# A change to a kernel

A Trainium2 kernel in raw Bass. Each change is traced through the code before it is run; then its result is given, and at the end why.

## The inputs

From the reference program:

~~~python
D_MODEL = 2048
BATCH = 1
SEQ = 256
DEPTH = 1
D_MIX = D_MODEL
D_RNN = D_MIX // 2
RNN_BLOCKS = 16
RNN_BLOCK = D_RNN // RNN_BLOCKS
CONV_WIDTH = 4
LRU_C = 8.0
MLA_HEADS = 8
QK_NOPE = 128
QK_ROPE = 64
V_HEAD = 128
D_ATT = MLA_HEADS * V_HEAD
Q_LORA = 512
KV_LORA = 512
ROPE_THETA = 10000.0
Q_BLOCK = 128
EPS = 1e-6
IN_SPLITS = (D_RNN, D_RNN, Q_LORA, KV_LORA, QK_ROPE, D_ATT)
D_IN = D_RNN + D_RNN + Q_LORA + KV_LORA + QK_ROPE + D_ATT
ADA_SCALE = 0.5
DEPTH_2 = 2
CHUNK = 64
N_A_LAYERS = DEPTH_2 // 2
N_B_LAYERS = DEPTH_2 - N_A_LAYERS
HEAD_DIM = 128
A_HEADS = D_MODEL // (2 * HEAD_DIM)
A_QK_WIDTH = A_HEADS * 2 * HEAD_DIM
A_V_WIDTH = A_HEADS * 2 * HEAD_DIM
B_HEADS = D_MODEL // HEAD_DIM
B_WIDTH = B_HEADS * HEAD_DIM
ROT_DIM = HEAD_DIM // 4
ROPE_THETA_2 = 500000.0
D_FF = 256 * ((8 * D_MODEL // 3 + 255) // 256)
CONV_WIDTH_2 = 3
_drawn_inputs = setup_inputs
def setup_inputs(seed=0):
    out = dict(first_inputs(seed))
    for name, value in second_inputs(seed + 1).items():
        if name != "x":
            out[name + "_2"] = value
    return out
def setup_inputs(seed=0):
    import zlib
    import numpy as np
    out = dict(_drawn_inputs(seed))
    spreads = {}
    factors = {'conv_b': 4.911,
     'b_rg_a': 25.26,
     'b_rg_x': 8.0,
     'q_a_norm': 8.0,
     'kv_a_norm': 8.0,
     'q_norm_nope': 8.0,
     'q_norm_rope': 8.0,
     'k_norm_nope': 8.0,
     'k_norm_rope': 8.0,
     'ffn_norm_g_2': 3.305,
     'a_q_norm_g_2': 3.837,
     'a_k_norm_g_2': 4.109,
     'a_lambda_k2_2': 44.482,
     'a_subln_g_2': 3.412,
     'kv_norm_g_2': 16.426,
     'ffn_conv_b_2': 8.0}
    for name, (base, spread) in spreads.items():
        noise = np.random.default_rng([zlib.crc32(name.encode()), seed]).standard_normal(out[name].shape)
        drawn = base * np.exp(spread * noise) if base else spread * noise
        out[name] = __import__('jax').numpy.asarray(drawn.astype(out[name].dtype))
    for name, factor in factors.items():
        out[name] = (out[name] * factor).astype(out[name].dtype)
    return out
~~~

## The kernel

This version passes the check below. Parts that the changes do not touch are left out, as marked.

~~~python
from contextlib import ExitStack, contextmanager
import numpy as np
import concourse.bass as bass
from concourse import mybir
F32 = mybir.dt.float32
F32R = mybir.dt.float32r
BF16 = mybir.dt.bfloat16
I32 = mybir.dt.int32
ALU = mybir.AluOpType
ACT = mybir.ActivationFunctionType
AX_X = mybir.AxisListType.X
LN_EXP = "natural_log_exp_and_others"
P = 128
TOK = 256
# ... lines 15 to 17 left out
LORA = 512
LT = LORA // P
# ... lines 20 to 42 left out
UK = 4
RING = 4
# ... lines 45 to 48 left out
GATE_COLS = 1024
GATE_LOADS = KT * D // GATE_COLS
LORA_COLS = 2 * LORA + 2 * ROPE
U_PAIRS = [("nope", g) for g in range(4)] + [("rope", g) for g in range(2)] \
    + [("knope", g) for g in range(4)] + [("v", g) for g in range(4)]
N_U, N_GA = len(U_PAIRS), 16
# ... lines 55 to 57 left out
GR_AT = U_AT + N_U
# ... lines 59 to 63 left out
    _lora = _n < XR_AT and not any(q <= _n < q + 8 for q in QUARTER_AT)
    _size = LORA_COLS if _lora else UK * 256
    if _at + _size > ONE_SPACE:
        _at = 0
    ONE_SPAN.append((_at, _at + _size))
    _at += _size
LOW_PLACES, HIGH_PLACES = [5, 6, 0, 1, 2], [7, 4, 3]
HIGH_SPAN = [None] * GR_AT
for _n in range(ONE_UNITS - GR_AT):
    for _spans, _place in ((ONE_SPAN, LOW_PLACES[(_n + 2) % 5]), (HIGH_SPAN, HIGH_PLACES[_n % 3])):
        _spans.append((_place * UK * 256, (_place + 1) * UK * 256))
def users_of(span, n):
    return [m + 1 for m in range(n) for used in (ONE_SPAN[m], HIGH_SPAN[m])
# ... lines 77 to 83 stand in the diff
GA_BANK = [0, 2, 0, 2]
OUT_ORDER = [0, 2, 1, 3]
GR_READ = [4, 4, 3, 3]
GA_READ = [5, 4, 6, 5]
XR, GR, QC, KVC, KR, GA = 0, 1024, 2048, 2560, 3072, 3136
VEC_ROWS = [("c", 16), ("b_ada", 48), ("conv_w", 32), ("conv_b", 8), ("b_rg_a", 8), ("b_rg_x", 8),
            ("lru_lambda", 8),
            ("q_a_norm", 4), ("kv_a_norm", 4), ("q_norm_nope", 1), ("k_norm_nope", 1),
            ("q_norm_rope", 1), ("k_norm_rope", 1), ("attn_norm_g_2", 32), ("ffn_norm_g_2", 32),
            ("a_q_norm_g_2", 1), ("a_k_norm_g_2", 1), ("a_lambda_q1_2", 1), ("a_lambda_k1_2", 1),
            ("a_lambda_q2_2", 1), ("a_lambda_k2_2", 1), ("a_subln_g_2", 2), ("kv_norm_g_2", 16)]
VEC = {}
_at = 0
# ... lines 97 to 126 left out
class Tally:
    def __init__(self, sem):
        self.sem, self.n, self.turn, self.per = sem, 0, None, 0
    def now(self):
        return self.n if self.turn is None else self.turn * self.per + self.n
    def next(self, k=1):
        self.n += k
        return self.sem, self.now()
    def one(self):
        self.n += 1
        return self.sem, 1
SEMAPHORES = [
# ... lines 139 to 147 left out
class Tallies:
    def __init__(self, sems):
        (self.const_in, self.vec_in, self.x_in, self.pos_in, self.rgw_in,
# ... lines 151 to 159 left out
         self.stream_turned, self.stream_rows, self.rows_summed, self.rows_out, *slots) = [Tally(s) for s in sems]
        self.raw_in, self.unit_split = slots[:RING], slots[RING:]
        self.all = [self.const_in, self.vec_in, self.x_in, self.pos_in, self.rgw_in,
# ... lines 163 to 171 left out
                    self.stream_turned, self.stream_rows, self.rows_summed, self.rows_out, *slots]
    @contextmanager
    def turns(self, eng, count, **per):
        names = SEMAPHORES + [f"{name}{s}" for name in ("raw_in", "unit_split") for s in range(RING)]
        with eng.Fori(0, count) as i:
            start = [t.n for t in self.all]
            for t, name in zip(self.all, names):
                t.turn, t.per = i, per.get(name, 0)
            yield i
            moved = {name: t.n - n for name, t, n in zip(names, self.all, start) if t.n != n}
            assert moved == {k: v for k, v in per.items() if v}, f"a turn moves {moved}"
            for t, n in zip(self.all, start):
                t.n, t.turn = n + t.per * count, None
def splits(units):
    return {f"unit_split{s}": units // RING for s in range(RING)}
FIRST_SEMAPHORES = (
# ... lines 188 to 194 stand in the diff
    def __init__(self, sems):
        (self.zeroed, self.ada_used, self.mod_ready, self.mod_read, self.xm_ready, self.half_out, self.half_added, self.lora_read, self.w1_used,
# ... lines 197 to 203 stand in the diff
def ada_on_tensor(n):
    return n % KT >= ADA_SHARED.get(n // KT, KT)
def ada_taken(n):
    mine = ada_on_tensor(n)
    return sum(1 for m in range(n + 1) if ada_on_tensor(m) == mine)
N_VECTORS = len(VEC_ROWS) - 1 + 2 + 3 + 1
FIRST_PACK = 6
RES_STAGES = 6
UNIT = 64
FIRST_SLOT = 0
WEIGHTS_STEP, TILES_STEP, MOVING_SHIFT = 0, 64, 16
HALF_PAIR = 2 * UK * 256 + 52
WEIGHTS_SHIFT = 4
SLOT_PAIR = -(-2 * HALF_PAIR // 64) * 64
UNITS = 32 + 96 + 32 + 2 * (2 * 88 + 2 * 48) + 96 + 32
def vector_loads(t):
    for name, rows in VEC_ROWS[1:]:
        at = VEC[name]
# ... lines 222 to 228 left out
        elif len(src.shape) == 1:
# ... lines 230 to 240 left out
def program(nc, t, out, consts):
    ctx = ExitStack()
    with ctx:
        sems = [ctx.enter_context(nc.semaphore(n)) for n in SEMAPHORES]
        sems += [ctx.enter_context(nc.semaphore(f"{name}{s}")) for name in ("raw_in", "unit_split") for s in range(RING)]
        first_sems = [ctx.enter_context(nc.semaphore(n)) for n in FIRST_SEMAPHORES]
        def flat(tile):
            return tile.rearrange("p a b -> p (a b)")
        def sb(name, shape, dt=F32):
            return ctx.enter_context(nc.sbuf_tensor(name, [P, *shape], dt))
# ... lines 251 to 255 left out
        xm_high = nc.alloc_sbuf_tensor_at("xm_high", [P, KT, TOK], F32R, offset=nc.sbuf_base - KT * TOK * 4)
        h_kept = nc.dram_tensor("h_kept", (P, KT, TOK), F32, kind="Internal").ap()
# ... lines 258 to 261 left out
        w1 = nc.alloc_sbuf_tensor_at("w1", [P, ONE_SPACE], F32, offset=w1_at)
        w1_split = nc.alloc_sbuf_tensor_at("w1_split", [P, ONE_SPACE], F32R, offset=w1_at)
# ... lines 264 to 277 left out
        LR = nc.alloc_sbuf_tensor_at("LR", [P, 2, 2, 3 * P], F32R, offset=nc.sbuf_base - 4 * TOK * 4)
        S_high = nc.alloc_sbuf_tensor_at("S_high", [P, UK, 256], F32R, offset=nc.sbuf_base - 4 * TOK * 4)
# ... lines 280 to 294 left out
        xm = nc.alloc_sbuf_tensor_at("xm", [P, KT, TOK], F32, offset=xs_at)
        xm_low = nc.alloc_sbuf_tensor_at("xm_low", [P, KT, TOK], F32R, offset=xs_at)
        half = nc.alloc_sbuf_tensor_at("half", [P, KT, TOK], F32, offset=xs_at + KT * TOK * 4)
        gate_sum = [None, nc.alloc_sbuf_tensor_at("gate_sum1", [P, GATE_COLS], F32, offset=xs_at + KT * TOK * 4)]
        ys = moving_tiles(nc.alloc_sbuf_tensor_at("ys", [P, GROUP * 2 * TOK + 2 * MOVING_SHIFT // 4], F32R, offset=base), GROUP)
        class Overlay:
            def __init__(self, prefix, start):
                self.prefix, self.at = prefix, start
            def __call__(self, name, shape, dt=F32):
# ... lines 304 to 307 left out
                return nc.alloc_sbuf_tensor_at(self.prefix + name, [P, *shape], dt, offset=where)
        tail = base + 16 * 2 * TOK * 4 + 2 * MOVING_SHIFT
        aring = nc.alloc_sbuf_tensor_at("aring", [P, ADA_RING, 1024], F32, offset=base)
        qx = nc.alloc_sbuf_tensor_at("qx", [P, LT, TOK], F32, offset=base)
        kvx = nc.alloc_sbuf_tensor_at("kvx", [P, LT, TOK], F32, offset=base + LT * TOK * 4)
        xc = nc.alloc_sbuf_tensor_at("xc", [P, 4, 2, TOK], F32, offset=base + 8 * TOK * 4)
        ri = nc.alloc_sbuf_tensor_at("ri", [P, 4, 2, 2 * TOK], F32, offset=base + 16 * TOK * 4)
        ri_high = nc.alloc_sbuf_tensor_at("ri_high", [P, 4, UK, 256], F32R, offset=base + 16 * TOK * 4)
        o = Overlay("pro_", tail)
        xrow = o("xrow", [2, D])
        ada = o("ada", [2 * D])
        packs = o("packs", [PACKS, P])
        o = Overlay("one_", tail)
# ... lines 321 to 326 stand in the diff
        qn, kn = o("qn", [8, TOK]), o("kn", [8, TOK])
        v1 = o("v", [2, HEADS * V_DIM])
        qpe = o("qpe", [4, TOK])
        ssq = sb("ssq", [2, TOK])
        rx, rxT = sb("rx", [TOK]), sb("rxT", [2])
        kpe = sb("kpe", [TOK])
        cos1, sin1 = sb("cos1", [TOK]), sb("sin1", [TOK])
        ones_r = sb("ones_r", [P], F32R)
        tri_r = sb("tri_r", [P], F32R)
        o = Overlay("two_", tail)
        qA, kA, vA = o("q", [2, TOK]), o("k", [2, TOK]), o("v", [2, TOK])
        pA, wA, wTA = o("p", [2, 3 * P]), o("w", [3 * P]), o("wT", [3 * P])
        oA = o("o", [2, TOK])
        qturn, kturn = o("qturn", [2, TOK]), o("kturn", [2, TOK])
        o = Overlay("three_", tail)
        LB = [o(f"L{e}", [3 * P]) for e in range(2)]
        AB = [o(f"A{e}", [3 * P]) for e in range(2)]
# ... lines 344 to 359 left out
        def const(n, rows=P, cols=P):
            return cst[0:rows, n * P:n * P + cols]
# ... lines 362 to 368 left out
        def high_tiles(n):
            if n < U_AT:
                return ri_high[:, n - XR_AT, :, :]
            if n == U_AT:
                return S_high[:, :, :]
            if n < U_AT + N_UQ:
# ... lines 375 to 387 left out
        def _(sp):
            T = Tallies(sems)
# ... lines 390 to 400 left out
            def tiles(w, row, cols, rows=UK):
                return w[row:row + rows * P, cols].rearrange("(k p) n -> p k n", p=P)
            def whole(slot):
                return slot.rearrange("p (k n) -> p k n", k=UK)
            def pair(w, cols, blocks=KT, row=0):
                for k in range(0, blocks, UK):
                    n = min(UK, blocks - k)
                    load((lambda slot, n=n: slot[:, 0:n * 256].rearrange("p (k n) -> p k n", k=n),
                          tiles(w, row + k * P, cols, n)))
# ... lines 410 to 414 left out
            def ada_load(part, r):
# ... lines 416 to 418 left out
                if n >= ADA_RING:
                    m = n - ADA_RING
                    sp.wait_ge((F.ada_product if ada_on_tensor(m) else F.ada_used).sem, ada_taken(m))
# ... lines 422 to 439 left out
            def gate_load():
# ... lines 441 to 444 left out
                r, c = n % KT, 2 * D + (n // KT) * GATE_COLS
                sp.dma_start(raw[:, n % RING, :], w_ada[r * P:(r + 1) * P, c:c + GATE_COLS])\
# ... lines 447 to 477 left out
                ada_load(4, r)
                if r % 2 == 0:
                    quarter_load(r // 2, 1)
            for k in range(8, 12):
                lora_load(k)
            for i in range(8):
                quarter_load(i, 2)
                for r in range(4 * i, 4 * i + 4):
                    ada_load(5 + r // KT, r % KT)
            for k in range(12, KT):
                lora_load(k)
            for _ in range(RING):
# ... lines 490 to 496 stand in the diff
                    w = t["w_uq"][0].rearrange("(k p) (h e) -> p k h e", p=P, e=NOPE + ROPE)
                else:
                    w = t["w_ukv"][0].rearrange("(k p) (h e) -> p k h e", p=P, e=NOPE + V_DIM)
                per, e0, e1 = {"nope": (2, 0, NOPE), "rope": (4, NOPE, NOPE + ROPE), "knope": (2, 0, NOPE),
# ... lines 501 to 507 stand in the diff
            for i in range(4):
                quarter_load(4 + i, 3)
                for _ in range((4, 4, 4, 1)[i]):
                    gate_load()
            for n in range(N_GA):
                pair_load(GA + 256 * (n // 4), n % 4)
                if n < 5:
                    gate_load()
            assert gate_loads[0] == GATE_LOADS
            def output_product(w, row=0, blocks=KT):
                per = 2 * -(-blocks // UK)
                with T.turns(sp, 4, **splits(per)) as i:
# ... lines 520 to 530 left out
            for n in range(8):
                cols = slice(n * 256, (n + 1) * 256)
                for u in OUT_ORDER:
                    load((whole, tiles(w_out, u * UK * P, cols)))
                if n == 0:
                    for u in range(4):
                        tiles_back = slice(u * UK, (u + 1) * UK)
                        sp.wait_ge(F.w1_used.sem, ONE_UNITS - 3 + u)
                        sp.dma_start(h[:, tiles_back, :], h_kept[:, tiles_back, :]).then_inc(F.h_back.sem, 16)
            def ffn(layer):
                up = t["ffn_w_up_2"][layer]
                for g in range(2):
                    with T.turns(sp, GROUP // 2, **splits(2 * UK)) as i:
                        for e in range(2):
                            for k in range(0, KT, UK):
                                load(*((lambda slot, z=z: whole(slot)[:, :, z * P:(z + 1) * P],
# ... lines 547 to 572 left out
        def _(pe):
            T = Tallies(sems)
# ... lines 575 to 584 left out
            def unit_product(a, right, k0, blocks, before=None, tokens_out=False):
# ... lines 586 to 588 left out
                for k in range(k0, min(k0 + UK, blocks)):
# ... lines 590 to 592 left out
                    high, low = both_halves[:, 0, :], both_halves[:, 1, :]
                    x, first, last = right(k), k == 0, k == blocks - 1
                    for j in range(2):
                        cols = slice(j * P, j * P + P)
                        if tokens_out:
                            wide = (a[:, j, :], x[:, cols], both_halves)
                            short = (a[:, j, 0:256], x[:, 256 + j * P:256 + j * P + P], high)
                        else:
                            wide = (a[:, j, :], high[:, cols], x)
                            short = (a[:, j, 0:256], low[:, cols], x[:, 0:TOK])
# ... lines 603 to 611 left out
            def rows_pair(right, blocks, after):
                a = next_acc()
                for n, k0 in enumerate(range(0, blocks, UK)):
# ... lines 615 to 619 left out
                    for k, j in [(k, j) for j in range(2) for k in here] if final else [(k, j) for k in here for j in range(2)]:
                        high, low = [half_of(part, s)[:, (k - k0) * 256:(k - k0 + 1) * 256] for part in range(2)]
                        x_high, x_low = [right(k)[:, part * TOK + j * P:part * TOK + (j + 1) * P] for part in range(2)]
                        out, last = a[:, j, 0:256], k == blocks - 1
                        pe.matmul(out, x_high, high, start=k == 0, stop=False)
                        pe.matmul(out, x_high, low, start=False, stop=False)
                        mm = pe.matmul(out, x_low, high, start=False, stop=last)
# ... lines 627 to 672 left out
            def mod_columns(part):
                pe.wait_ge(F.ada_used.sem, ada_taken(KT * part + ADA_SHARED.get(part, KT) - 1))
# ... lines 675 to 687 left out
            def ada_products(part):
                out = (scores, sums)[part]
                for r in range(ADA_SHARED[part], KT):
# ... lines 691 to 696 left out
                    mm.then_inc(F.ada_product.sem, 1)
# ... lines 698 to 700 left out
            def lora(k):
                w = lora_rows(one_unit())
                pe.wait_ge(F.xm_ready.sem, k + 1)
                for c in range(2 * LT):
# ... lines 705 to 707 left out
                mm.then_inc(F.w1_used.sem, 1)
            def two_tiles(out, right, k0, tokens_out=False, after=None):
                w = unit_tiles(one_unit())
                for j in range(2):
                    for k in range(UK):
                        x = right[:, k0 + k, :]
                        here = (x[:, j * P:(j + 1) * P], w[:, k, :]) if tokens_out else (w[:, k, j * P:(j + 1) * P], x)
                        mm = pe.matmul(out(j), *here, start=k == 0, stop=k == UK - 1)
                mm.then_inc(F.w1_used.sem, 1)
            def split_unit():
                n = one_units[0]
                one_units[0] += 1
# ... lines 720 to 733 stand in the diff
                x_high, x_low = xm_high[:, k0 + k, :], xm_low[:, k0 + k, :]
                pe.matmul(out, high[:, k, cols], x_high, start=first, stop=False)
                pe.matmul(out, high[:, k, cols], x_low, start=False, stop=False)
                return pe.matmul(out, low[:, k, cols], x_high, start=False, stop=last)
            def halves(b):
                return lambda j: b[:, j * TOK:(j + 1) * TOK]
            def quarter(q, columns=()):
                for i in range(8):
                    n = 8 * q + i
                    if n == 0:
                        pe.wait_ge(*F.turned_read.next())
                    if 2 <= n <= 9:
# ... lines 746 to 780 left out
            def lora_sums(what):
# ... lines 782 to 788 left out
                for c in range(1 if what == "kr" else LT):
                    mm = pe.matmul(mixed[:, 0:TOK], m, squares[c // 2][:, c % 2, :], start=c == 0,
                                   stop=what == "kr" or c == LT - 1)
                mm.then_inc(F.sums_ready.sem, 1)
            def head_sums(n):
# ... lines 794 to 798 left out
                pe.matmul(sums[:, :], m, flat(sq[n % 2][:, :, :]), start=True, stop=True).then_inc(F.sums_ready.sem, 1)
# ... lines 800 to 804 left out
            for read in F.bank_read:
                read.n = 1
            last_read = {b: (F.bank_read[b].sem, 1) for b in range(4)}
            def take(*banks, read=None):
                for b in banks:
                    pe.wait_ge(*last_read[b])
                read = read or F.bank_read[banks[0]].next()
# ... lines 812 to 814 left out
            def latent_scores(hd):
                pe.wait_ge(*F.scores_read.next())
                r = ROPE * (hd % 2)
                for m in range(2):
                    q, w = slice(m * P, m * P + P), P * (m + 1)
                    at = m * P
                    pe.matmul(scores[:, at:at + w], qn[:, hd, q], kn[:, hd, 0:w], start=True, stop=False)
                    pe.matmul(scores[:, at:at + w], qpe[r:r + ROPE, hd // 2, q], kpe[r:r + ROPE, 0:w], start=False, stop=False)
                    mm = pe.matmul(scores[:, at + w - P:at + w], identb[:, :], causalb[:, :], start=False, stop=True)
                mm.then_inc(F.scores_ready.sem, 1)
            def latent_turn(hd):
                pe.wait_ge(*T.weights_ready.next())
                pe.wait_ge(*F.turned_read.next())
                for k in range(3):
                    mm = pe.transpose(turned[:, k * P:k * P + P], p1[hd % 2][:, k * P:k * P + P], ident)
# ... lines 830 to 851 left out
            def gate_sums(step):
# ... lines 853 to 855 left out
                n = GATE_COLS // P
# ... lines 857 to 861 left out
            for i in range(4):
                out = halves((turned, sums)[i] if i < 2 else take(XR_BANK[i]))
                high, low = split_unit()
                for j in range(2):
                    for k in range(UK):
                        cols, x = slice(j * P, (j + 1) * P), xm_high[:, 3 * UK + k, :]
                        pe.matmul(out(j), high[:, k, cols], x, start=j == 0 and k == 0, stop=False)
                        pe.matmul(out(j), low[:, k, cols], x, start=False, stop=False)
                if i == 0:
                    pe.wait_ge(F.last_lows.sem, 1)
                for j in range(2):
                    for k in range(UK):
                        mm = pe.matmul(out(j), high[:, k, j * P:(j + 1) * P], xm_low[:, 3 * UK + k, :], start=False,
                                       stop=j == 1 and k == UK - 1)
                mm.then_inc(F.w1_used.sem, 1)
                if i < 3:
                    lora_sums(("q", "kv", "kr")[i])
            rope_turn(kpe[:, :], 1, 0)
            for n, (what, g) in enumerate(U_PAIRS):
                if what == "v" and g == 0:
                    pe.wait_ge(T.rgw_in.sem, 64)
                if g == 0:
                    pe.wait_ge(F.bank_read[1 if what in ("nope", "rope") else 3].sem, 1)
# ... lines 885 to 892 stand in the diff
                    head_sums(n - 1)
                if n >= 2 and U_PAIRS[n - 2][0] == "rope":
                    rope_turn(flat(qpe[:, 2 * (n - 6):2 * (n - 6) + 2, :]), n, n - 5)
                if what == "v":
                    recurrent_gates(g)
            def attention(slot):
                at = slot - 2
                if at % 2 == 0 and 0 <= at < 16:
                    latent_scores(at // 2)
                if at % 2 == 0 and 2 <= at < 18:
                    latent_turn(at // 2 - 1)
                if at >= 5 and (at - 5) % 4 == 0:
# ... lines 905 to 911 stand in the diff
                out = halves(take(GR_BANK[i]))
                high, low = split_unit()
                for j in range(2):
                    for k in range(UK):
                        mm = three_products(out(j), high, low, j, k, 3 * UK, k == 0, k == UK - 1)
                mm.then_inc(F.w1_used.sem, 1)
                attention(i)
            for g in range(4):
                b = GA_BANK[g]
                take(b, b + 1)
                for u in range(4):
                    high, low = split_unit()
                    for k in range(UK):
                        for j in range(2):
                            mm = three_products(bank(b + j)[:, 0:TOK], high, low, j, k, u * UK, u == 0 and k == 0,
# ... lines 927 to 1045 left out
            def diff_sums(n):
                pe.wait_ge(*T.sq_ready.next())
                sums_bank()
                pe.matmul(sums[:, :], ones[:, :], flat(sq[n][:, :, :]), start=True, stop=True).then_inc(T.sums_ready.sem, 1)
# ... lines 1050 to 1177 left out
        def _(act):
            T = Tallies(sems)
# ... lines 1180 to 1182 left out
            def hi(n=1):
                for _ in range(n):
# ... lines 1185 to 1191 left out
                    f(half_of(0, s), raw[:, s, :], ACT.Copy)\
                        .then_inc(T.hi_ready.sem, 1)
            def split(to):
                act.wait_ge(*T.split_me.next())
                f(to[0], to[1], ACT.Copy).then_inc(T.hi_out.sem, 1)
            def root(width, n, to=None):
                act.wait_ge(*T.sums_ready.next())
                r = flat(rs[:, :, :])[:, 0:width] if to is None else to
# ... lines 1200 to 1218 left out
            for g in range(KT // 2):
# ... lines 1220 to 1223 left out
                f(flat(sq[g % 2][:, :, :]), here[:, :], ACT.Square).then_inc(F.sq_ready.sem, 1)
                f(flat(h[:, 2 * g:2 * g + 2, :]), here[:, :], ACT.Copy).then_inc(*read.one())
# ... lines 1226 to 1231 left out
            def columns(first, last):
                act.wait_ge(*F.turned_ready.next())
                for n, k in enumerate(range(first, last)):
                    r = PACK_ROWS[k]
                    w = f(vcol[:, k * P:k * P + r], turned[:, n * P:n * P + r], ACT.Copy)
# ... lines 1237 to 1246 left out
            for i in range(8):
                act.wait_ge(F.w1_used.sem, QUARTER_AT[0] + i + 1)
                f(flat(half[:, 2 * i:2 * i + 2, :]), (turned, sums)[i % 2][:, :], ACT.Copy).then_inc(F.half_out.sem, 1)
# ... lines 1250 to 1256 left out
            act.dma_start(h_kept, h[:, :, :]).then_inc(F.h_kept.sem, 16)
            act.wait_ge(F.h_kept.sem, 16)
            act.wait_ge(F.xm_ready.sem, KT)
            for u in range(4):
                f(xm_high[:, u * UK:(u + 1) * UK, :], xm[:, u * UK:(u + 1) * UK, :], ACT.Copy).then_inc(F.high_ready.sem, 1)
            high_units = [XR_AT]
            def high(count=1):
                for _ in range(count):
# ... lines 1265 to 1268 left out
                    f(high_tiles(n), unit_tiles(n), ACT.Copy).then_inc(F.high_out.sem, 1)
            high(4)
            act.wait_ge(F.w1_used.sem, XR_AT)
            for p in range(2):
                w = f(flat(sq[p][:, :, :]), bank(p), ACT.Square)
            w.then_inc(F.sq_ready.sem, 1)
            for p in range(2):
                w = f(flat(S[p][:, :, :]), bank(2 + p), ACT.Square)
# ... lines 1277 to 1279 left out
            for n, to, read in ((LORA, roots[0], F.lora_read), (LORA, roots[1], F.lora_read), (ROPE, roots[2], F.lora_read)):
                act.wait_ge(*F.sums_ready.next())
                root_of(mixed[:, 0:TOK], n, to, read, F.rs_ready)
                if to is roots[0]:
                    act.wait_ge(F.bank_read[1].sem, 1)
                    act.wait_ge(F.w1_used.sem, XR_AT + 1)
                    f(flat(qx_high[:, :, :]), flat(qx[:, :, :]), ACT.Copy).then_inc(F.latent_high.sem, 1)
                if to is roots[1]:
                    high(2)
            high(2)
            F.sums_read.n += 1
            def head_root(n):
                act.wait_ge(*F.sums_ready.next())
                if n == 0:
                    act.wait_ge(F.bank_read[3].sem, 1)
                else:
                    act.wait_ge(F.heads_out.sem, 1 + n)
                root_of(sums[:, :], ROPE if U_PAIRS[n][0] == "rope" else NOPE, flat(rs[:, :, :]), F.sums_read, F.rs_ready)
# ... lines 1298 to 1304 left out
                    w.then_inc(*read.one())
            for n, (what, g) in enumerate(U_PAIRS):
                if 0 <= n - 1 and U_PAIRS[n - 1][0] != "v":
                    head_root(n - 1)
                if what == "v" and g == 0:
                    act.preload_act_table(ACT.Sigmoid)
                if n == N_U - 1:
                    high(2)
                if what == "v" and g:
                    gates(g - 1)
                act.wait_ge(F.w1_used.sem, U_AT + n + 1)
                if what != "v":
                    f(flat(sq[n % 2][:, :, :]), bank(U_BANK[n]), ACT.Square).then_inc(F.sq_ready.sem, 1)
# ... lines 1318 to 1326 stand in the diff
            one_minus = (sq[0], sq[1], rs, tmp[1])
            act.wait_ge(F.scores_read.sem, F.scores_read.now())
            act.wait_ge(F.turned_read.sem, 12)
            for it in range(4):
                for e in range(2):
                    c = 2 * it + e
                    w = f(one_minus[it][:, e, :], ri[:, it, e, 0:TOK], ACT.Tanh, scale=sp8[:, 0, c:c + 1])
            w.then_inc(*T.act_step.one())
            high()
            act.preload_act_table_set(LN_EXP)
            act.wait_ge(T.act_step.sem, T.act_step.now())
            for it in range(4):
                for e in range(2):
# ... lines 1340 to 1342 left out
            high()
# ... lines 1344 to 1352 left out
            def latent_turned(hd):
                act.wait_ge(*F.turned_ready.next())
                f(pT1[hd % 2][:, :], turned[:, 0:3 * P], ACT.Copy).then_inc(*F.turned_read.one())
            def att_split(it):
                act.wait_ge(F.mixed_read.sem, 4 + it)
                f(ys[:, 8 + 2 * it:10 + 2 * it, 0:TOK], tmp[0][:, :, :], ACT.Copy).then_inc(T.hi_out.sem, 1)
            def rnn_split(it):
                split((ys[:, 2 * it:2 * it + 2, 0:TOK], S[1][:, :, :]))
            def att_gate(g):
                act.wait_ge(F.w1_used.sem, GA_AT + 4 * (g + 1))
                f(S[0][:, :, :], acc[GA_BANK[g] // 2][:, :, 0:TOK], ACT.Silu).then_inc(F.bank_read[GA_BANK[g]].sem, 1)
            def rnn_gate(i):
                act.wait_ge(F.bank_read[GR_BANK[i]].sem, GR_READ[i])
                here = half[:, 8 + 2 * i:10 + 2 * i, :]
                f(here, here, ACT.Silu).then_inc(T.for_dve.sem, 1)
            for hd in range(8):
                it = hd // 2
                if hd % 2 == 0 and it >= 2:
                    rnn_split(it - 2)
                    att_split(it - 2)
                if hd:
                    latent_turned(hd - 1)
                if hd in (0, 7):
                    high()
                weights(p1[hd % 2], hd % 2, SM1, F.scores_ready, F.scores_read)
                if hd % 2 == 0:
# ... lines 1379 to 1382 left out
                elif it:
                    if it < 3:
                        high()
# ... lines 1386 to 1392 left out
                if hd < 7:
                    high(1 if hd in (0, 3, 5) else 2)
# ... lines 1395 to 1406 left out
            def turned_to(to, width=3 * P):
                act.wait_ge(*T.turned_ready.next())
                f(to, turned[:, 0:width], ACT.Copy).then_inc(*T.turned_read.one())
            def residual_product(units=8, squares=True, stored=False, ahead=0, table=True, woven=False):
                def store(e, at, before):
                    act.wait_ge((T.store0, T.store1)[e].sem, before)
                    turned_to(flat(ob[e][:, :, :]), 2 * TOK)
# ... lines 1414 to 1416 left out
                def two_pairs(first, i=None, final=False):
                    for e in range(2):
# ... lines 1419 to 1429 left out
                        if final and e == 0:
                            act.wait_ge(T.stream_turned.sem, 1)
                            f(flat(fin[1][:, :, :]), mixed[:, :], ACT.Copy).then_inc(T.stream_rows.sem, 1)
# ... lines 1433 to 1556 left out
            def stick_high(e):
                act.wait_ge(*T.breaks_ready.next())
                f(LR[:, e, 0, :], LB[e][:, :], ACT.Copy).then_inc(T.breaks_high.sem, 1)
# ... lines 1560 to 1611 left out
        def _(dve):
            T = Tallies(sems)
            F = FirstBlock(first_sems)
            pairs = [0]
            tt, ts, stt = dve.tensor_tensor, dve.tensor_scalar, dve.scalar_tensor_tensor
# ... lines 1617 to 1621 left out
            def split_units(count=1):
                for _ in range(count):
# ... lines 1624 to 1626 left out
                    tt(half_of(1, s), raw[:, s, :], half_of(0, s), ALU.subtract).then_inc(T.unit_split[s].sem, 1)
            def evac(out_tiles, tiles=2, units=4, by=None, split=0):
# ... lines 1629 to 1635 left out
                if by == "rows":
                    tt(out_tiles, out_tiles, both(rx), ALU.mult).then_inc(*T.acc_read.one())
# ... lines 1638 to 1649 left out
            def lo(to, src):
                dve.wait_ge(*T.hi_out.next())
                tt(to[:, :, TOK:2 * TOK], src, to[:, :, 0:TOK], ALU.subtract).then_inc(*T.lo_out.one())
# ... lines 1653 to 1687 left out
            def modulated(part):
# ... lines 1689 to 1697 left out
                tt(*here, ALU.add).then_inc(*F.mod_read.one())
# ... lines 1699 to 1707 left out
            def normed_tiles(g):
                two_tiles = slice(2 * g, 2 * g + 2)
                step(tt(xm[:, two_tiles, :], h[:, two_tiles, :], rs[:, 0, :].unsqueeze(1).to_broadcast([P, 2, TOK]), ALU.mult))
# ... lines 1711 to 1721 left out
            def quarter_out(q, i):
                dve.wait_ge(F.w1_used.sem, QUARTER_AT[q] + i + 1)
                here = half[:, 2 * i:2 * i + 2, :]
                tt(here, two((turned, sums)[i % 2]), here, ALU.add).then_inc(F.half_added.sem, 1)
# ... lines 1726 to 1729 left out
            tt(small[:, 0:1], col("a_lambda_q1_2"), col("a_lambda_k1_2"), ALU.mult)
            tt(small[:, 1:2], col("a_lambda_q2_2"), col("a_lambda_k2_2"), ALU.mult).then_inc(*T.cols_ready.one())
# ... lines 1732 to 1746 left out
            step(ts(turns_of[:, :, :], turns_of[:, :, :], ROUND, ROUND, ALU.add, ALU.subtract))
# ... lines 1748 to 1776 left out
            step(tt(s_, e_, p_, ALU.mult))
            ada_rows(3, 2, 3)
            own()
            step(tt(s2, s_, s_, ALU.mult))
# ... lines 1781 to 1801 left out
            step(tt(small[:, 4:5], small[:, 3:4], small[:, 2:3], ALU.subtract))
# ... lines 1803 to 1820 left out
            def rotate(x, m, turned_x, cos, sin, ready, read):
                dve.wait_ge(*ready.next())
                tt(m, turned_x, sin, ALU.mult).then_inc(*read.one())
                step(tt(x, x, cos, ALU.mult))
                own()
                return tt(x, x, m, ALU.add)
            def lora_out(what):
                dve.wait_ge(F.rs_ready.sem, 2 if what == "q" else 3)
                for k in range(LT):
                    p = k // 2 + (0 if what == "q" else 2)
                    w = stt((qx if what == "q" else kvx)[:, k, :], bank(p)[:, (k % 2) * TOK:(k % 2 + 1) * TOK],
                            col(what + "_a_norm", k), rs[:, 0 if what == "q" else 1, :], ALU.mult, ALU.mult)
                    if k % 2:
                        w.then_inc(*F.bank_read[p].one())
# ... lines 1835 to 1840 left out
            def rnn_in(it):
                dve.wait_ge(F.w1_used.sem, XR_AT + it + 1)
                out = (turned[:, :], sums[:, :], bank(0), bank(1))[it]
                read = (F.turned_read, F.sums_read, F.bank_read[0], F.bank_read[1])[it]
# ... lines 1845 to 1847 left out
                tt(here, out.rearrange("p (a b) -> p a b", a=2), here, ALU.add).then_inc(*read.one())
                branch_added.append(read.now())
            def conv(it):
                dve.wait_ge((F.turned_read, F.sums_read, F.bank_read[0], F.bank_read[1])[it].sem, branch_added[it])
# ... lines 1852 to 1875 left out
            def gate_row(count=1):
                for _ in range(count):
                    next_row()
# ... lines 1879 to 1891 left out
            def xm_lows(u):
                tiles = slice(u * UK, (u + 1) * UK)
                dve.wait_ge(F.high_ready.sem, u + 1)
                return tt(xm_low[:, tiles, :], xm[:, tiles, :], xm_high[:, tiles, :], ALU.subtract)
            low_units = [XR_AT]
            def low(count=1):
                for _ in range(count):
                    n = low_units[0]
                    low_units[0] += 1
                    dve.wait_ge(F.high_out.sem, n - XR_AT + 1 - (N_U - N_UQ if n >= GR_AT else 0))
                    tt(low_tiles(n), unit_tiles(n), high_tiles(n), ALU.subtract).then_inc(F.low_out.sem, 1)
            gate_row(4)
            for u in range(3):
                xm_lows(u)
# ... lines 1906 to 1912 stand in the diff
            tt(flat(qx_low[:, :, :]), flat(qx[:, :, :]), flat(qx_high[:, :, :]), ALU.subtract).then_inc(F.latent_low.sem, 1)
            lora_out("kv")
            low()
            rope_key()
            low()
            for it in range(1, 4):
                rnn_in(it)
            low()
            dve.wait_ge(T.table_ready.sem, 4)
            step(rotate(kpe[:, :], tmp[0][:, 0, :], mixed[:, 0:TOK], cos1[:, :], sin1[:, :], F.mixed_ready, F.mixed_read))
            conv(0)
# ... lines 1924 to 1936 stand in the diff
                    rope_out(U_PAIRS[n - 2][1])
            def maxima(e, scale, scores_ready):
                dve.wait_ge(*scores_ready.next())
                for m in range(2):
                    w = dve.tensor_reduce(small[:, 32 + 2 * e + m:33 + 2 * e + m],
                                          scores[:, m * P:m * P + (m + 1) * P], axis=AX_X, op=ALU.max)
                step(w)
                own()
                ts(small[:, 24 + 2 * e:26 + 2 * e], small[:, 32 + 2 * e:34 + 2 * e], -scale, None, ALU.mult)\
                    .then_inc(*T.max_ready.one())
            def latent_weights(hd):
                e = hd % 2
                dve.wait_ge(*F.scores_read.next())
# ... lines 1950 to 1956 left out
            def rnn_squares(it):
# ... lines 1958 to 1960 left out
                step(tt(a2[:, :, :], a, a, ALU.mult))
# ... lines 1962 to 1965 left out
                step(tt(ix, ix, xc[:, it, :, :], ALU.mult))
            def rnn_scan(it):
# ... lines 1968 to 1970 left out
                step(tt(ix, ix, one_minus[it][:, :, :], ALU.mult))
# ... lines 1972 to 1976 left out
            def att_out(g):
                dve.wait_ge(F.bank_read[GA_BANK[g]].sem, GA_READ[g])
                dve.wait_ge(*F.mixed_ready.next())
                tt(tmp[0][:, :, :], two(mixed), S[0][:, :, :], ALU.mult).then_inc(*F.mixed_read.one())
            def att_lo(it):
                lo(ys[:, 8 + 2 * it:10 + 2 * it, :], tmp[0][:, :, :])
            def rnn_gate(i):
                dve.wait_ge(F.w1_used.sem, GR_AT + i + 1)
                here = half[:, 8 + 2 * i:10 + 2 * i, :]
                tt(here, two(bank(GR_BANK[i])), here, ALU.add).then_inc(F.bank_read[GR_BANK[i]].sem, 1)
            def rnn_out(i):
                dve.wait_ge(*T.for_dve.next())
                own()
                tt(S[1][:, :, :], xc[:, i, :, :], half[:, 8 + 2 * i:10 + 2 * i, :], ALU.mult).then_inc(*T.split_me.one())
            def rnn_lo(i):
                own(T.split_me)
                lo(ys[:, 2 * i:2 * i + 2, :], S[1][:, :, :])
# ... lines 1994 to 1999 stand in the diff
                maxima(hd % 2, SM1, F.scores_ready)
                if hd == 0:
                    rnn_gate(3)
                if hd % 2 == 0 and it >= 2:
                    rnn_lo(it - 2)
                    att_lo(it - 2)
                if hd % 2 == 0:
                    if it >= 2:
                        own(T.lo_out)
                    rnn_squares(it)
                else:
                    rnn_scan(it)
                latent_weights(hd)
                if hd % 2 and it:
                    low()
                    rnn_out(it - 1)
                    att_out(it - 1)
                    if hd < 7:
# ... lines 2018 to 2024 stand in the diff
            att_lo(2)
            own(T.lo_out)
            rnn_out(3)
            split_units(1)
            rnn_lo(3)
            dve.wait_ge(T.gate_summed.sem, 2)
            tt(mod[:, 2 * KT:3 * KT], sums[:, 0:KT], vcol[:, VEC["b_ada"] + 2 * KT:VEC["b_ada"] + 3 * KT], ALU.add)\
                .then_inc(F.sums_read.sem, 1)
            att_out(3)
            split_units(1)
            att_lo(3)
            def residual_product(blocks=KT, gain=None, stored=False, gated=False, first_splits=4, woven=False):
                units = -(-blocks // UK)
                def rows_of_last_pair():
# ... lines 2039 to 2042 left out
                    for m in range(2):
                        dve.wait_ge(T.rows_summed.sem, m + 1)
                        tt(ob[1][:, m, :], a[:, m, 0:256], fin[1][:, m, :], ALU.add).then_inc(T.rows_out.sem, 1)
                def two_pairs(first, i=None, final=False):
                    for e in range(2):
# ... lines 2048 to 2062 left out
                        else:
                            w = tt(fin[e][:, :, :] if stored else h[:, tiles, :], h[:, tiles, :], S[e][:, :, :], ALU.add)
                        w.then_inc(*T.res_ready.one())
                        if gain is not None:
# ... lines 2067 to 2073 left out
                            else:
                                w = tt(ssq[:, :, :], ssq[:, :, :], sq[e][:, :, :], ALU.add)
# ... lines 2076 to 2085 left out
            dve.wait_ge(F.h_back.sem, 4 * 16)
# ... lines 2087 to 2091 left out
            def head_turn(x, turned_x):
                here, m = x[0:ROT, :, :], tmp[1][0:ROT, :, :]
                dve.wait_ge(*T.turn_in.next(32))
                tt(m, turned_x[0:ROT, :, :], both(sinA)[0:ROT, :, :], ALU.mult)
                step(tt(here, here, both(cosA)[0:ROT, :, :], ALU.mult))
                own()
                tt(here, here, m, ALU.add).then_inc(*T.heads_out.one())
# ... lines 2099 to 2112 left out
            def diff_out(turn=None, last=False):
# ... lines 2114 to 2120 left out
                tt(sq[0][:, 0, :], sq[0][:, 0, :], sq[0][:, 1, :], ALU.add).then_inc(*T.out_squares.one())
# ... lines 2122 to 2180 left out
            def ffn(layer):
# ... lines 2182 to 2185 left out
                def pair_of_tiles(g, ds, e):
# ... lines 2187 to 2197 left out
                    tt(tmp[e][:, 0, :], UG[e][:, 0, 2:2 + TOK], cv[e][:, :], ALU.mult).then_inc(*T.split_me.one())
# ... lines 2199 to 2238 left out
            def stick_breaks(e, bank_read):
# ... lines 2240 to 2246 left out
                tt(ends(a), ends(z), twice(C_CAP), ALU.min)
                dve.tensor_copy(a[:, P:TOK], z[:, P:TOK]).then_inc(*bank_read.one())
                own()
                tt(ends(l), ends(l), twice(C_STRICT), ALU.mult).then_inc(T.breaks_ready.sem, 1)
            def stick_low(e):
                dve.wait_ge(*T.breaks_high.next())
                tt(LR[:, e, 1, :], LB[e][:, :], LR[:, e, 0, :], ALU.subtract).then_inc(*T.weights_ready.one())
            def stick_logs(e):
                dve.wait_ge(*T.mixed_ready.next())
                tt(AB[e][:, :], AB[e][:, :], mixed[:, 0:3 * P], ALU.subtract).then_inc(*T.mixed_read.one())
# ... lines 2257 to 2265 left out
            def two_query_pairs(first, i=None):
                for e in range(2):
# ... lines 2268 to 2273 left out
                    if live:
                        dve.tensor_copy(vcur[:, :, :], vB[:, :, before:before + 256] if first else
                                        vB[:, :, bass.ds(i * 512 + before, 256)])
                        for k, bank_read in enumerate((T.scores_read, T.turned_read)):
# ... lines 2278 to 2280 left out
                            stick_breaks(k, bank_read)
# ... lines 2282 to 2300 left out
            for k, bank_read in enumerate((T.scores_read, T.turned_read)):
# ... lines 2302 to 2304 left out
                stick_breaks(k, bank_read)
# ... lines 2306 to 2331 left out
~~~

## The check

Each version is built for the chip and then run in the instruction-level simulator with its race detector on. The run must end, and the outputs must be finite and agree with the reference within bounds. A version can fail by a data race, a semaphore race, a deadlock, NaN or inf, wrong values, a read of memory that it has not written, or a refusal by the build. The simulator fills memory that was never written with NaN and refuses most reads of bytes that still belong to an earlier tile.

## Change 1, to the kernel above

~~~diff
--- before.py
+++ after.py
@@ -77,7 +77,7 @@
             if used and used[0] < span[1] and span[0] < used[1]]
 ONE_FREE = [max(users_of(ONE_SPAN[n], n) + [n - ONE_RING + 1, 0]) for n in range(ONE_UNITS)]
 HIGH_FREE = [max(users_of(HIGH_SPAN[n], n)) if n >= GR_AT else 0 for n in range(ONE_UNITS)]
-N_UQ = 6
+N_UQ = 10
 for _n in range(U_AT + 1, U_AT + N_UQ):
     HIGH_FREE[_n] = XR_AT + 1 + _n - U_AT if _n < U_AT + 4 else _n - 2
 XR_BANK, U_BANK, GR_BANK = [None, None, 0, 1], [(n + 2) % 4 for n in range(N_U)], [0, 1, 2, 3]
@@ -188,7 +188,7 @@
     ["zeroed", "ada_used", "mod_ready", "mod_read", "xm_ready", "half_out", "half_added", "lora_read", "w1_used",
      "one_turned_ready", "one_turned_read", "one_sums_ready", "one_sums_read", "one_sq_ready", "one_rs_ready",
      "one_scores_ready", "one_scores_read", "one_mixed_ready", "one_mixed_read", "one_heads_out", "rgw_zeroed", "pack_in",
-     "ada_product", "high_ready", "high_out", "low_out", "h_kept", "h_back", "last_lows", "latent_high", "latent_low"]
+     "ada_product", "high_ready", "high_out", "low_out", "h_kept", "h_back", "last_lows", "latent_high", "latent_low", "kv_high", "kv_low"]
     + [f"ada_in{s}" for s in range(ADA_RING)] + [f"w1_in{s}" for s in range(ONE_RING)]
     + [f"bank_read{b}" for b in range(4)] + [f"gate_in{s}" for s in range(RING)])
 class FirstBlock:
@@ -197,7 +197,7 @@
          self.turned_ready, self.turned_read, self.sums_ready, self.sums_read, self.sq_ready, self.rs_ready,
          self.scores_ready, self.scores_read, self.mixed_ready, self.mixed_read, self.heads_out, self.rgw_zeroed,
          self.pack_in, self.ada_product, self.high_ready, self.high_out, self.low_out,
-         self.h_kept, self.h_back, self.last_lows, self.latent_high, self.latent_low, *slots) = [Tally(s) for s in sems]
+         self.h_kept, self.h_back, self.last_lows, self.latent_high, self.latent_low, self.kv_high, self.kv_low, *slots) = [Tally(s) for s in sems]
         self.ada_in, slots = slots[:ADA_RING], slots[ADA_RING:]
         self.w1_in, slots = slots[:ONE_RING], slots[ONE_RING:]
         self.bank_read, self.gate_in = slots[:4], slots[4:]
@@ -321,6 +321,8 @@
         rgw = o("rgw", [2, 8, P])
         gate_sum[0] = nc.alloc_sbuf_tensor_at("gate_sum0", [P, GATE_COLS], F32, offset=o.at)
         qx_high = nc.alloc_sbuf_tensor_at("qx_high", [P, LT, TOK], F32R, offset=base + 16 * TOK * 4)
+        kvx_high = nc.alloc_sbuf_tensor_at("kvx_high", [P, LT, TOK], F32R, offset=o.at + GATE_COLS * 4)
+        kvx_low = S_high
         qx_low = nc.alloc_sbuf_tensor_at("qx_low", [P, LT, TOK], F32R, offset=base)
         p1 = [o(f"p{e}", [3 * P]) for e in range(2)]
         pT1 = [o(f"pT{e}", [3 * P]) for e in range(2)]
@@ -490,7 +492,7 @@
                 gate_load()
             for i in range(4):
                 quarter_load(i, 3)
-                if i in (1, 2):
+                if i in (1, 2, 3):
                     gate_load()
             for n, (what, g) in enumerate(U_PAIRS):
                 if what in ("nope", "rope"):
@@ -501,7 +503,7 @@
                              "v": (2, NOPE, NOPE + V_DIM)}[what]
                 one_load(*((lambda n, j=j: unit_tiles(n)[:, :, j * (256 // per):(j + 1) * (256 // per)],
                             w[:, :, per * g + j, e0:e1]) for j in range(per)))
-                if n in (3, 4, 5, 6, 10, 11, 12, 13):
+                if n in (4, 5, 6, 10, 11, 12, 13):
                     gate_load()
                 if n == 6:
                     recurrent_load()
@@ -720,14 +722,14 @@
                 F.w1_in[n % ONE_RING].n += UNIT
                 pe.wait_ge(*F.low_out.next())
                 return high_tiles(n), low_tiles(n)
-            def query_tiles(out):
+            def up_tiles(out, x_high, x_low):
                 high, low = split_unit()
                 for j in range(2):
                     for k in range(UK):
                         cols = slice(j * P, (j + 1) * P)
-                        pe.matmul(out(j), high[:, k, cols], qx_high[:, k, :], start=k == 0, stop=False)
-                        pe.matmul(out(j), high[:, k, cols], qx_low[:, k, :], start=False, stop=False)
-                        mm = pe.matmul(out(j), low[:, k, cols], qx_high[:, k, :], start=False, stop=k == UK - 1)
+                        pe.matmul(out(j), high[:, k, cols], x_high[:, k, :], start=k == 0, stop=False)
+                        pe.matmul(out(j), high[:, k, cols], x_low[:, k, :], start=False, stop=False)
+                        mm = pe.matmul(out(j), low[:, k, cols], x_high[:, k, :], start=False, stop=k == UK - 1)
                 mm.then_inc(F.w1_used.sem, 1)
             def three_products(out, high, low, j, k, k0, first, last):
                 cols = slice(j * P, (j + 1) * P)
@@ -885,8 +887,12 @@
                 if n == 0:
                     pe.wait_ge(F.latent_low.sem, 1)
                 out = halves(take(U_BANK[n], read=(F.heads_out.sem, 2 + n) if what != "v" else None))
-                if n < N_UQ:
-                    query_tiles(out)
+                if n == 6:
+                    pe.wait_ge(F.kv_low.sem, 1)
+                if n < 6:
+                    up_tiles(out, qx_high, qx_low)
+                elif n < N_UQ:
+                    up_tiles(out, kvx_high, kvx_low)
                 else:
                     two_tiles(out, kvx, 0, tokens_out=what == "v")
                 if n >= 1:
@@ -905,7 +911,7 @@
                     latent_out((at - 5) // 4)
                 if slot == 0:
                     gate_sums(0)
-                if slot == 18:
+                if slot == 19:
                     gate_sums(1)
             F.mixed_read.n = 2
             for i in range(4):
@@ -1318,9 +1324,12 @@
                 else:
                     f(v1[:, :, 256 * g:256 * g + 256], bank(U_BANK[n]).rearrange("p (m c) -> p m c", m=2), ACT.Copy)\
                         .then_inc(F.bank_read[U_BANK[n]].sem, 1)
-                if n in (1, 2):
+                if 1 <= n <= 6:
                     high()
                 if n == 2:
+                    act.wait_ge(F.bank_read[3].sem, 1)
+                    f(flat(kvx_high[:, :, :]), flat(kvx[:, :, :]), ACT.Copy).then_inc(F.kv_high.sem, 1)
+                if n == 6:
                     high_units[0] = GR_AT
             gates(3)
             high()
@@ -1906,7 +1915,7 @@
             low(4)
             dve.wait_ge(F.w1_used.sem, XR_AT)
             xm_lows(3).then_inc(F.last_lows.sem, 1)
-            gate_row(2)
+            gate_row(3)
             lora_out("q")
             rnn_in(0)
             dve.wait_ge(F.latent_high.sem, 1)
@@ -1924,13 +1933,16 @@
             for n in range(N_U + 2):
                 if n == 2 or n == 4 or n == 5:
                     conv({2: 1, 4: 2, 5: 3}[n])
-                if 1 <= n <= 3:
+                if 1 <= n <= 7:
                     low()
-                if n == 3:
+                if n == 4:
+                    dve.wait_ge(F.kv_high.sem, 1)
+                    tt(flat(kvx_low[:, :, :]), flat(kvx[:, :, :]), flat(kvx_high[:, :, :]), ALU.subtract).then_inc(F.kv_low.sem, 1)
+                if n == 7:
                     low_units[0] = GR_AT
-                if n >= N_U:
+                if N_U - 1 <= n <= N_U:
                     low()
-                gate_row({5: 1, 6: 1, 7: 2, 8: 2, 9: 2, 10: 3, 11: 3, 12: 3, 13: 3, 14: 1}.get(n, 0))
+                gate_row({8: 2, 9: 2, 10: 3, 11: 3, 12: 3, 13: 2, 14: 1}.get(n, 0))
                 if 0 <= n - 1 and n - 1 < N_U and U_PAIRS[n - 1][0] != "v":
                     head_out(n - 1)
                 if 0 <= n - 2 < N_U and U_PAIRS[n - 2][0] == "rope":
@@ -1994,6 +2006,7 @@
             F.scores_ready.n, F.scores_read.n = 8, 8
             for i in range(3):
                 low()
+                gate_row()
                 rnn_gate(i)
             for hd in range(8):
                 it = hd // 2
@@ -2018,7 +2031,7 @@
                         low()
                 else:
                     low(2)
-                if hd in (0, 1, 2, 4, 6):
+                if hd in (0, 1, 2, 4, 6, 7):
                     gate_row()
             split_units(1)
             rnn_lo(2)
~~~

### Trace

1. The diff, in order.
 - `N_UQ` goes 6 to 10; the `HIGH_FREE` loop covers U1..U9.
 - Semaphores `kv_high`, `kv_low` are added in both lists.
 - `kvx_high` is placed at `o.at + GATE_COLS * 4`; `kvx_low = S_high`.
 - sp: gate loads move (i = 3 gains one, n = 3 loses one).
 - pe: `query_tiles` becomes `up_tiles`; U6..U9 use split kvx and wait for `kv_low`; `gate_sums(1)` moves from slot 18 to 19.
 - act: `high()` runs at n = 1..6, and `kvx_high` is written at n = 2.
 - dve: `gate_row(3)`, lows at n = 1..7, `kvx_low` at n = 4, GR lows at n = 13 and 14, gate rows spread into the GR loop and hd 7.

2. Do the high and low counts match? ACT makes XR0..3, then U0..U3, then n = 1..6 gives U4..U9, and `high_units[0] = GR_AT` follows. That is 14. DVE makes XR0..3, U0..U2 before the loop, then n = 1..7 gives U3..U9, also 14. GR0 is unit XR_AT + 18, so its wait is 19 - (14 - 10) = 15, the 15th high. Lows for GR0 and GR1 were at n = 14, 15 and are now at n = 13, 14, again two. The counts agree.

3. Is a high tile overwritten while in use? `HIGH_FREE[_n] = _n - 2` gives U4 a wait for U1 used, U6 for U3, U9 for U6, a rotation of three places. The formula in `high_tiles` for this range is left out; period 3 is what the waits imply. `gates(g - 1)` later writes `ri` on ACT from n = 11, after ACT waited for `w1_used` of U10. All up-projection tiles that were split, U0..U9, are used by then. `qx_high`, last read at U5, is also free.

4. Is there a cycle among the engines? DVE at n takes the low of U(n+2), whose high comes from ACT at n - 1, after PE has used U(n-1). PE's U(n-1) takes a bank that was last held by U(n-5), read by `head_out(n-5)`. DVE issued that earlier. At n = 7: low U9, high at ACT n = 6, PE U6, `kv_low` from DVE n = 4, `kv_high` from ACT n = 2, `bank_read[3]` from the earlier `lora_out("kv")`. No cycle.

5. Gate rows. The total is 4 + 3 + (2+2+3+3+3+2+1 = 16) + 3 + 6 = 32, equal to `GATE_LOADS` = 16·2048/1024. Loads: 4 + 3 + 7 + 13 + 5 = 32. Row 6 needs load 6, issued after XR3, which `low(4)` already needed. Rows 7, 8 (n = 8) use loads after U4, U5. Row 10 (n = 9) uses the load after U10; rows 11..13 (n = 10) those after U11..U13. Row 14 (n = 11) uses a load after GR0, whereas before it was read at n = 10. Load 17 waits for row 13, load 21 for row 17 (n = 11), load 25 for row 21 (n = 13), load 26 for row 22 (n = 14). GR2 follows load 21 and GR3 follows load 25, in time for the lows at i = 0, 1; GA0 follows load 26 for i = 2. Row 31 at hd 7 needs load 31, which waits for row 27 at hd 1. No stall appears.

6. Does the later second sum collide? `gate_sum[1]` covers the first 4096 bytes of `half`, tiles 0..3. Row 16 now starts it at n = 11, after conv(1) at n = 2. `gate_sums(1)` at slot 19 comes after row 31 is issued at hd 7, and GA units occupy slots 4 to 19 if each advances one. The DVE wait for `gate_summed` 2 stands after all this. That closes.

7. Is `kvx_low` safe in `S_high`? That tile holds U0's high. DVE at n = 4 first waits for `kv_high`; ACT raised it after `w1_used` reached U_AT + 3, so PE had finished U0. Shape: [UK, 256] equals [LT, TOK], 1024 elements, F32R. PE waits for `kv_low` at n = 6 before reading. Hidden DVE helpers may use S, but the printed lines show no conflict.

8. Is `kvx_high` free memory? After `rgw`, let a = `o.at`. `gate_sum[0]` is a .. a+4096, without advancing `o`. `kvx_high` is LT·TOK·4 = 4096 bytes at a+4096 .. a+8192, also without advancing `o`. The overlay then hands out from a: `p1` two of 1536 bytes, a .. a+3072; `pT1` two of 1536, a+3072 .. a+6144; `qn` [8, 256] from a+6144 to a+14336. The overlay's body is partly left out; alignment padding would move these only by small amounts. The overlap with `pT1` is harmless, since `pT1` is written in the attention phase. The last 2048 bytes of `kvx_high` are a+6144 .. a+8192, which are `qn` heads 0 and 1.

9. Who holds those bytes when? U0 is ("nope", 0), weights for heads 0 and 1; DVE runs `head_out(0)` at n = 1, and `latent_scores(0)` and (1) later read `qn[:, hd, q]`. ACT writes all of `kvx_high` at n = 2. Is the pair raced? ACT at n = 2 ran `head_root(1)` first, with `act.wait_ge(F.heads_out.sem, 1 + n)` = 2. PE's `read=(F.heads_out.sem, 2 + n)` says value 2 is `head_out(0)` done. So the two writes are ordered, with ACT second. `head_out(0)` is not repeated.

10. The effect: `qn` heads 0 and 1 end as kvx tiles 2 and 3, finite rounded latents. Later `head_out` calls for g = 1..3 write heads 2..7 above a+8192. The up products for U6..U9 read `kvx_high` intact. PE reads the damaged `qn` after its wait for `kv_low`, so no race shows. The bytes are written, so no NaN arises. Every query of two of eight heads is replaced, and the q and k norm gains are scaled by 8, so the softmax weights change greatly.

11. Weighing: counts, gate loads and the `S_high` reuse hold on the printed lines. The certain fault on every schedule is the ordered overwrite of `qn` heads 0 and 1 by `kvx_high`. The forecast is finite but wrong outputs; the remaining doubt is the overlay's hidden lines.

Verdict before the run: it gives wrong values (chance of passing: 8 in 100).

### Result

The version read memory that it had not written, or went out of bounds.

~~~text
RuntimeError: Attempt to read data for sbuf tensor one_qn_77 (id: 61) accessed memory that's potentially conflicting with
  - kvx_high_71 (line 324, 
~~~

## Trying a fix

Steps 8 to 10 found this. The message's one_qn read meets kvx_high, placed at line 324: its last 2048 bytes are `qn` heads 0 and 1. The message is cut after that line number. A place unused from ACT n = 2 through U9 is needed; `v1`, first written at n = 10, supplies it.

~~~diff
--- before.py
+++ after.py
@@ -322,5 +322,4 @@
         gate_sum[0] = nc.alloc_sbuf_tensor_at("gate_sum0", [P, GATE_COLS], F32, offset=o.at)
         qx_high = nc.alloc_sbuf_tensor_at("qx_high", [P, LT, TOK], F32R, offset=base + 16 * TOK * 4)
-        kvx_high = nc.alloc_sbuf_tensor_at("kvx_high", [P, LT, TOK], F32R, offset=o.at + GATE_COLS * 4)
         kvx_low = S_high
         qx_low = nc.alloc_sbuf_tensor_at("qx_low", [P, LT, TOK], F32R, offset=base)
@@ -329,4 +328,5 @@
         qn, kn = o("qn", [8, TOK]), o("kn", [8, TOK])
         v1 = o("v", [2, HEADS * V_DIM])
+        kvx_high = nc.alloc_sbuf_tensor_at("kvx_high", [P, LT, TOK], F32R, offset=o.at - LT * TOK * 4)
         qpe = o("qpe", [4, TOK])
         ssq = sb("ssq", [2, TOK])
~~~

The last 4096 bytes of `v1` hold `kvx_high`. ACT rewrites them only after U10 is used, so after PE's U9 reads and, through `kv_low`, DVE's read. No space is added. The prologue's `ada` and `packs` once lay there; their reads likely end before XR. The remaining risks are hidden uses of `S`, which holds `kvx_low`, and the overlay's rounding. The repair more likely passes than not. Chance of passing: 80 in 100.

The patched version passed the check.

The pass bears out the cause and the new place. The patch cures the fault: no wait is added and no part of the change is given up. One phrase is false without padding: "`ada` and `packs` once lay there"; `ada` ends at tail + 32768, while `kvx_high` starts at tail + 34816. The remark on their last reads guessed at left-out lines. The patched version was not run on a chip.

## Why change 1 failed

The rule is the check's stated one: most reads of bytes that still belong to an earlier tile are refused, as this one was, even when waits order the two writes and the read. Here the write of `kvx_high` came after `head_out(0)`, so the bytes were no longer `qn`'s. The version before the change passed, so no read of `qn` met another tensor's bytes there; `gate_sum[0]` ends 2048 bytes below `qn`, with no alignment padding.

A chip would be harmed too: by the code, latents replace the `nope` parts of the queries of heads 0 and 1.

The trace in hindsight. The real cause was reached in steps 8 to 10; the class was wrong. Step 10 says "The bytes are written, so no NaN arises" and goes on to finite wrong values. It assumed that a read of overwritten bytes runs through to the comparison. The refusal comes before the outputs can be compared, so the run ended there, and the finite wrong output was never seen. Step 10 also says too much with "Every query of two of eight heads is replaced": only the `nope` parts in `qn` are overwritten, while the rope parts stay in `qpe`.

Recounted, these numbers stand: 32 gate rows and 32 loads, 14 highs and 14 lows before the GR units, and tiles 2 and 3 as the overlapping part. One number in step 5 is wrong: it puts row 17 at n = 11, but n = 11 takes rows 14 to 16 and row 17 falls at n = 12. That is still before the low at i = 0, so the slip does not change the step's conclusion. The pass of the patched version, which moved only `kvx_high`, agrees with these counts and with the reuse of `S_high` in step 7.

To carry over. When a tensor is placed by hand at an overlay offset that is not advanced, add up the bytes of the tensors allocated after it, and of those before it where the offset reaches back, and compare live ranges. If a live tensor is overwritten under another name and then read, this simulator refuses most such reads, before wrong values can show.
